# A change to a kernel

A Trainium2 kernel in raw Bass. Each change is traced through the code before it is run; then its result is given, and at the end why.

## The inputs

From the reference program:

~~~python
D_MODEL = 1024
BATCH = 1
SEQ = 2048
DEPTH = 1
DEC_BATCH = 8
DEC_SEQ = 8
PAST_LEN = 8192
PAGE_SIZE = 128
MIX_DIM = D_MODEL
SSD_D_INNER = MIX_DIM // 2
SSD_HEAD_DIM = 64
SSD_HEADS = SSD_D_INNER // SSD_HEAD_DIM
SSD_GROUPS = 2
SSD_HEADS_PER_GROUP = SSD_HEADS // SSD_GROUPS
D_STATE = 128
CONV_K = 4
CONV_DIM = SSD_D_INNER + 2 * SSD_GROUPS * D_STATE
CHUNK = 128
ATTN_DIM = MIX_DIM - SSD_D_INNER
ATTN_HEAD_DIM = 64
N_HEADS = ATTN_DIM // ATTN_HEAD_DIM
N_KV_HEADS = 2
Q_PER_KV = N_HEADS // N_KV_HEADS
KV_DIM = N_KV_HEADS * ATTN_HEAD_DIM
WINDOW = 128
N_BUCKETS = 32
MAX_EXACT = N_BUCKETS // 2
MAX_DISTANCE = 128
N_MEM = 256
CA_HEADS = 4
CA_HEAD_DIM = 128
CA_DIM = CA_HEADS * CA_HEAD_DIM
D_FF = -(-8 * D_MODEL // (3 * 256)) * 256
IN_DIM = SSD_D_INNER + CONV_DIM + SSD_HEADS + ATTN_DIM + 2 * KV_DIM
EPS = 1e-6
kernel_name = 'hymba_ssd_swa_sink_t5_xattn_step'
~~~

The reference program's inputs, by name, type and shape:

~~~text
x_prompt: float32 [1, 2048, 1024]
x_sample: float32 [8, 8, 1024]
mem_prompt: float32 [1, 256, 1024]
state_conv: float32 [1, 8, 3, 1024]
state_ssm: float32 [1, 8, 8, 64, 128]
cache_swa_k: float32 [1, 8, 128, 2, 64]
cache_swa_v: float32 [1, 8, 128, 2, 64]
cache_mem_k: float32 [1, 8, 256, 4, 128]
cache_mem_v: float32 [1, 8, 256, 4, 128]
rel_bias: float32 [32, 8]
g_mix: float32 [1, 1024]
w_in: float32 [1, 1024, 2312]
conv_w: float32 [1, 4, 1024]
conv_b: float32 [1, 1024]
dt_bias: float32 [1, 8]
a_log: float32 [1, 8]
d_skip: float32 [1, 8]
g_ssd_norm: float32 [1, 512]
sinks: float32 [1, 8]
w_out: float32 [1, 1024, 1024]
g_cross: float32 [1, 1024]
g_mem: float32 [1, 1024]
w_cq: float32 [1, 1024, 512]
w_ck: float32 [1, 1024, 512]
w_cv: float32 [1, 1024, 512]
w_co: float32 [1, 512, 1024]
g_ffn: float32 [1, 1024]
w_gate: float32 [1, 1024, 2816]
w_up: float32 [1, 1024, 2816]
w_down: float32 [1, 2816, 1024]
g_final: float32 [1024]
~~~

## The kernel

This version passes the check below. Parts that the changes do not touch are left out, as marked.

~~~python
from contextlib import ExitStack
from itertools import chain
import concourse.bass as bass
from concourse import mybir
F32 = mybir.dt.float32
F32R = mybir.dt.float32r
I32 = mybir.dt.int32
ALU = mybir.AluOpType
ACT = mybir.ActivationFunctionType
AX_X = mybir.AxisListType.X
P = 128
D = 1024
KT = D // P
SEQ = 2048
TB = 512
NBLK = SEQ // TB
C = TB // P
NB, TS = 8, 8
S = NB * TS
HS = 8
HP = 64
NST = 128
CONVD = 1024
KV = 2
QJ = 4
WIN = 128
NMEM = 256
CH = 4
DFF = 2816
FT = DFF // P
EPS = 1e-6
NEG = -1e30
COL_Z, COL_X, COL_DT, COL_Q, COL_K, COL_V = 0, 512, 1536, 1544, 2056, 2184
RING = 3
AHEAD = 2
RLEN = 383
HID = 6
PV_MIX, PV_CROSS, PV_FFN, PV_FINAL, PV_MEM, PV_CB, PV_CW, PV_SSD = 0, 8, 16, 24, 32, 40, 48, 80
PV_ROWS = 84
WIN1 = [("k", 0)]
WIN2 = [("q", 0), ("x", 0), ("x", 1), ("q", 1), ("x", 2), ("x", 3), ("q", 2), ("x", 4), ("x", 5), ("q", 3),
        ("x", 6), ("x", 7), ("z", 0)]
WIN3 = [("v", 0), ("z", 1), ("z", 2), ("z", 3)]
FIRST = [("k", 0), ("v", 0), ("q", 0), ("q", 1), ("x", 0), ("q", 2), ("x", 1), ("q", 3), ("x", 2), ("x", 3),
         ("z", 0), ("x", 4), ("x", 5), ("z", 1), ("x", 6), ("x", 7), ("z", 2), ("z", 3)]
FG = [(0, 4), (4, 8), (8, 12), (12, 16), (16, 20), (20, 22)]
FORDER = ([("gu", f) for f in range(0, 5)] + [("d", 0)] + [("gu", f) for f in range(5, 9)] + [("d", 1)]
          + [("gu", f) for f in range(9, 13)] + [("d", 2)] + [("gu", f) for f in range(13, 17)] + [("d", 3)]
          + [("gu", f) for f in range(17, 22)] + [("d", 4), ("d", 5)])
def down_panels(g):
    return 2 if g == len(FG) - 1 else 4
def ffn_steps():
    steps = []
    for kind, i in FORDER:
        if kind == "gu":
            steps += [("gate", i, 0), ("up", i, 0)]
        else:
            steps += [("down", i, n) for n in range(down_panels(i))]
    return steps
def panel_order():
# ... lines 61 to 69 stand in the diff
        if b + 1 < NBLK:
            order += [("I", b + 1, role) for role in WIN3]
        order += [("F", b, step) for step in ffn_steps()]
    return order
def panel_parts(key, w_in, w_out, w_cq, w_co, w_gate, w_up, w_down):
    def cols(w, c, n=P):
        return w[:, c:c + n].rearrange("(k p) n -> p k n", p=P)
    stage, _, i = key
    if stage == "I":
        role, j = i
        if role == "q":
            return [(P, 0, 64, cols(w_in, COL_Q + 64 * j, 64)),
                    (P, 64, 64, cols(w_in, COL_Q + 256 + 64 * j, 64))], KT, 1
        c0 = {"k": COL_K, "v": COL_V, "x": COL_X, "z": COL_Z}[role] + j * P
        return [(P, 0, P, cols(w_in, c0))], KT, 1
    if stage == "W":
        c = slice(i * P, i * P + P)
        top = w_out[0:512, c].rearrange("(k p) n -> p k n", p=P)
        att = w_out[512:1024, c].rearrange("(v j d) n -> v d j n", v=KV, j=QJ)
        return [("top", top), ("kv", att)], KT, 1
    if stage == "Q":
        return [(P, 0, P, cols(w_cq, i * P))], KT, 1
    if stage == "O":
        return [(256, 0, 256, w_co[:, i * 256:i * 256 + 256].rearrange("(k p) n -> p k n", p=P))], 4, 2
    kind, f, n = i
    if kind == "down":
        f0, f1 = FG[f]
        outs = KT // down_panels(f)
        src = w_down[f0 * P:f1 * P, n * outs * P:(n + 1) * outs * P].rearrange("(k p) n -> p k n", p=P)
        return [(outs * P, 0, outs * P, src)], f1 - f0, outs
    return [(P, 0, P, cols(w_gate if kind == "gate" else w_up, f * P))], KT, 1
def panel_dmas(slot, parts):
    out = []
    for part in parts:
        if part[0] == "top":
            out.append((slot.rearrange("p (k n) -> p k n", n=P)[:, 0:4, :], part[1]))
        elif part[0] == "kv":
            tiles = slot.rearrange("p (k n) -> p k n", n=P)
            for v in range(KV):
                out.append((tiles[64 * v:64 * v + 64, 4:8, :], part[1][v]))
        else:
            n, c0, cn, src = part
            kn = src.shape[1]
            out.append((slot[:, 0:kn * n].rearrange("p (k n) -> p k n", n=n)[:, :, c0:c0 + cn], src))
    return out
def weight_panels(w_in, w_out, w_cq, w_co):
    def cols(w, c, n=P):
        return w[:, c:c + n].rearrange("(k p) n -> p k n", p=P)
    panels = []
    for i in range(8):
        panels.append(([(0, KT, 0, P, cols(w_in, COL_X + i * P))], KT, 1))
    panels.append(([(0, KT, 0, P, cols(w_in, COL_K))], KT, 1))
    panels.append(([(0, KT, 0, P, cols(w_in, COL_V))], KT, 1))
    for j in range(QJ):
        panels.append(([(0, KT, 0, 64, cols(w_in, COL_Q + 64 * j, 64)),
                        (0, KT, 64, 64, cols(w_in, COL_Q + 256 + 64 * j, 64))], KT, 1))
    for i in range(4):
        panels.append(([(0, KT, 0, P, cols(w_in, COL_Z + i * P))], KT, 1))
    for n in range(KT):
# ... lines 129 to 131 left out
        panels.append(([(0, 4, 0, P, top), ("kv", att)], KT, 1))
    for n in range(CH):
        panels.append(([(0, KT, 0, P, cols(w_cq, n * P))], KT, 1))
    for n in range(4):
        panels.append(([("wide", w_co[:, n * 256:n * 256 + 256].rearrange("(k p) n -> p k n", p=P))], 4, 2))
    return panels
def panel_slices(slot, parts):
    tiles = slot.rearrange("p (k n) -> p k n", n=P)
    out = []
    for part in parts:
        if part[0] == "kv":
            for v in range(KV):
                out.append((tiles[64 * v:64 * v + 64, 4:8, :], part[1][v]))
        elif part[0] == "wide":
            out.append((slot.rearrange("p (k n) -> p k n", n=256), part[1]))
        else:
            k0, kn, c0, cn, src = part
            out.append((tiles[:, k0:k0 + kn, c0:c0 + cn], src))
    return out
def rsqrt(dve, v, r, t):
    dve.tensor_scalar(r.bitcast(I32), v.bitcast(I32), 1, None, ALU.arith_shift_right)
    dve.drain()
    dve.tensor_scalar(r.bitcast(I32), r.bitcast(I32), -1.0, float(0x5F3759DF), ALU.mult, ALU.add)
    dve.drain()
    for _ in range(3):
        dve.scalar_tensor_tensor(t, r, -0.5, r, ALU.mult, ALU.mult)
        dve.drain()
        dve.tensor_tensor(t, t, v, ALU.mult)
        dve.drain()
        dve.scalar_tensor_tensor(r, t, 1.5, r, ALU.add, ALU.mult)
        dve.drain()
def build(nc, x_prompt, x_sample, mem_prompt, state_conv, state_ssm, cache_swa_k, cache_swa_v,
          cache_mem_k, cache_mem_v, rel_bias, g_mix, w_in, conv_w, conv_b, dt_bias, a_log, d_skip,
          g_ssd_norm, sinks, w_out, g_cross, g_mem, w_cq, w_ck, w_cv, w_co, g_ffn, w_gate, w_up, w_down,
          g_final, bucket_onehot, row_mask,
          y_prompt, y_sample, p_conv, p_ssm, p_swa_k, p_swa_v, p_mem_k, p_mem_v,
          s_conv, s_ssm, s_swa_k, s_swa_v):
    w_in, w_out, w_cq, w_ck, w_cv, w_co = (w[0] for w in (w_in, w_out, w_cq, w_ck, w_cv, w_co))
    w_gate, w_up, w_down = w_gate[0], w_up[0], w_down[0]
    bias_rows = nc.dram_tensor("bias_rows", [HS, RLEN], F32)
    xT_dram = nc.dram_tensor("xT_dram", [P, KT, SEQ], F32)
    r_dram = nc.dram_tensor("r_dram", [SEQ], F32)
    kmh_dram = nc.dram_tensor("kmh_dram", [P, CH * NMEM], F32)
    kml_dram = nc.dram_tensor("kml_dram", [P, CH * NMEM], F32)
    vm_dram = nc.dram_tensor("vm_dram", [P, 2 * CH * P], F32)
    order = panel_order()
    NPAN = len(order)
    pos = {key: n for n, key in enumerate(order)}
    panels = [panel_parts(key, w_in, w_out, w_cq, w_co, w_gate, w_up, w_down) for key in order]
    first_out = [0]
    for p in panels:
        first_out.append(first_out[-1] + p[2])
    NOUT = first_out[-1]
    first_dma = {}
    on_slot = [0] * RING
    for n, (parts, _, _) in enumerate(panels):
        on_slot[n % RING] += sum(KV if part[0] == "kv" else 1 for part in parts)
        first_dma[n] = on_slot[n % RING]
    def out_of(stage, b, i, m=0):
        return first_out[pos[(stage, b, i)]] + m
    bank_of, ev_engine, ev_count = [], [], []
    counts = {"A": 0, "D": 0}
    turn = 0
    for n, (stage, b, i) in enumerate(order):
        for m in range(panels[n][2]):
            if stage == "W" and i in (2, 3):
                bank_of.append(2 + i)
            else:
                bank_of.append(6 + turn % 2)
                turn += 1
            by_act = (stage == "I" and i[0] in ("v", "z")) or (stage == "F" and i[0] == "gate")
            eng = "A" if by_act else "D"
            counts[eng] += 1
            ev_engine.append(eng)
            ev_count.append(counts[eng])
    before_on_bank = {}
    latest = {}
    for o in range(NOUT):
        if bank_of[o] >= 6 and bank_of[o] in latest:
            before_on_bank[o] = latest[bank_of[o]]
        latest[bank_of[o]] = o
    XR = 4
    x_tiles, x_before = [], []
    for b in range(NBLK):
        w0 = pos[("W", b, 0)]
        if b == 0:
            use = [(i, "n", i) for i in range(KT)]
        else:
            use = [(0, "n", 0), (1, "n", 1), (1, "n", 2), (2, "r", 0), (2, "r", 1), (3, "r", 2), (3, "r", 3),
                   (3, "n", 3)]
            use += [t for i in range(4, KT) for t in ((i, "r", i), (i, "n", i))]
        use = [t for t in use if t[1] == "r" or b + 1 < NBLK]
        for j, (_, kind, i) in enumerate(use):
            x_tiles.append((kind, b + (kind == "n"), i))
            x_before.append(w0 + (5 if b == 0 else 4) if j < XR else min(w0 + use[j - XR][0] + 6, NPAN))
    x_index = {t: n for n, t in enumerate(x_tiles)}
    def x_uses(n):
        return 16 * (n // XR + 1)
    with ExitStack() as whole:
        def sb(name, shape, dt=F32, scope=whole):
            return scope.enter_context(nc.sbuf_tensor(name, shape, dt))
        G = whole.enter_context(nc.psum_tensor("G", [P, 6, 512], F32))
        L = whole.enter_context(nc.psum_tensor("L", [P, 2, 512], F32))
        ident = sb("ident", [P, P])
        ones = sb("ones", [P, P])
        tri_le = sb("tri_le", [P, P])
        tri_gt = sb("tri_gt", [P, P])
        pv = sb("pv", [P, PV_ROWS])
        dtb = sb("dtb", [P, HS])
        nega = sb("nega", [P, HS])
        dsk = sb("dsk", [P, HS])
        snk = sb("snk", [P, HS])
        wdt = sb("wdt", [P, KT, HS])
        small = sb("small", [P, 12, 16])
        diag = sb("diag", [P, TB])
        def bank(i):
            return G[:, i, :] if i < 6 else L[:, i - 6, :]
        def g_of(row, i):
            return pv[:, row + i:row + i + 1]
        phase_count = [0]
        def clear(sems):
            nums = sorted(x.num for x in sems)
            cuts = [0] + [i for i in range(1, len(nums)) if nums[i] != nums[i - 1] + 1] + [len(nums)]
# ... lines 255 to 295 left out
        w_raw = at("w_raw", O_RAW, [P, RING, D])
        w_hi = at("w_hi", O_HI, [P, RING, D], F32R)
        w_lo = at("w_lo", O_LO, [P, RING, D], F32R)
        hT = at("hT", O_H, [P, KT, TB])
        xin = at("xin", O_H, [P, 2, D])
        xout = at("xout", O_H + 8192, [P, 2, KT, P])
        xT0 = at("xT0", O_A, [P, KT, TB])
        xin0 = at("xin0", O_B, [P, C, D])
# ... lines 304 to 337 left out
        yout = at("yout", O_M, [P, 2, D])
# ... lines 339 to 365 left out
        mem = at("mem", O_A + 16384, [P, 2, D])
# ... lines 367 to 381 left out
        names = ([f"w_in{r}" for r in range(RING)] + [f"xt_in{r}" for r in range(XR)]
                 + ["hi_ready", "lo_ready", "lin_out", "ev_A", "ev_D", "made", "consts", "pv_in", "par_in", "params", "pvt", "rowt", "rsb",
# ... lines 384 to 387 left out
                    "n1_t", "n1_h", "n1_l", "n2_h", "n2_l", "n3_t", "n3_h", "n3_l",
# ... lines 389 to 442 left out
        def r_group(dve, g):
            dve.wait_ge(s["x_sq"], 4 * g + 4)
            cols = slice(4 * g, 4 * g + 4)
            dve.tensor_scalar(rx[:, 2, cols], ssx[:, cols], 1.0 / D, EPS, ALU.mult, ALU.add)
# ... lines 447 to 452 left out
        piece_index = {piece: n for n, piece in enumerate(PIECES)}
        SSD_BEATS = 19
        EXTRA = [[] for _ in range(SSD_BEATS)]
        for i in range(3 * C):
            EXTRA[3 * (i // 2) + 2 * (i % 2) if i < 2 else 3 * (i // 2) + 1 + i % 2].append(("x", C + i))
        for i, piece in enumerate(PIECES[4:]):
            EXTRA[1 + i].append(piece)
# ... lines 460 to 532 left out
        def memory_norm(dve):
            dve.wait_ge(s["ssq"], 2)
            v, r, t = small[:, 1, 0:2], small[:, 2, 0:2], small[:, 3, 0:2]
            dve.tensor_scalar(v, small[:, 0, 0:2], 1.0 / D, EPS, ALU.mult, ALU.add)
# ... lines 537 to 541 left out
        with main as blk:
# ... lines 543 to 551 left out
            def _(sp):
                def load_panel(n):
                    if n >= RING:
                        sp.wait_ge(s["lo_ready"], n - RING + 1)
                    for dst, src in panel_dmas(w_raw[:, n % RING, :], panels[n][0]):
                        sp.dma_start(dst, src).then_inc(s[f"w_in{n % RING}"], 16)
                def load_x_tile(t):
                    kind, b, i = x_tiles[t]
                    if t >= XR:
# ... lines 561 to 563 left out
                        else:
                            sp.wait_ge(s["ev_D"], ev_count[out_of("W", b0, i0)])
# ... lines 566 to 592 left out
                for n in range(NPAN):
# ... lines 594 to 600 left out
                    for b in range(NBLK):
                        w0 = pos[("W", b, 0)]
# ... lines 603 to 639 left out
                        if 1 <= b < NBLK - 1 and n == pos[("F", b - 1, STEPS[12])]:
# ... lines 641 to 660 left out
            def _(pool):
# ... lines 662 to 678 left out
                for n in range(NPAN):
                    if n == pos[("W", 0, 2)]:
# ... lines 681 to 685 left out
                    w = panels[n][1] * panels[n][2] * P
# ... lines 687 to 690 left out
            def _(act):
                def round_panel(n):
                    if n >= NPAN:
                        return
                    act.wait_ge(s[f"w_in{n % RING}"], 16 * first_dma[n])
                    if n >= RING:
                        act.wait_ge(s["lin_out"], first_out[n - RING + 1])
                    w = panels[n][1] * panels[n][2] * P
                    act.activation(w_hi[:, n % RING, 0:w], w_raw[:, n % RING, 0:w], ACT.Copy)\
                       .then_inc(s["hi_ready"], 1)
# ... lines 701 to 703 left out
                def square(b, j, n, out):
                    i = KT * (3 * b + j) + n
                    act.wait_ge(s["ev_D"], ev_count[out])
# ... lines 707 to 709 left out
                def in_slot(b, n, role):
                    round_panel(n + AHEAD)
                    kind, j = role
                    o = first_out[n]
                    if kind == "x":
# ... lines 715 to 719 left out
                        act.activation(T2[:, j % 2, :], bank(bank_of[o]), ACT.Identity, bias=g_of(PV_CB, j),
                                       scale=g_of(PV_CW + 24, j)).then_inc(s["cacc0"], 1)
                    elif kind == "z":
                        act.wait_ge(s["lin_out"], o + 1)
                        act.activation(zs[:, j, :], bank(bank_of[o]), ACT.Silu).then_inc(s["ev_A"], 1)
                    elif kind == "v":
                        act.wait_ge(s["lin_out"], o + 1)
                        act.activation(vT[:], bank(bank_of[o]), ACT.Copy).then_inc(s["ev_A"], 1)
                    elif kind == "k":
# ... lines 729 to 732 left out
                        act.activation(k_h[:, WIN:WIN + TB], bank(bank_of[o]), ACT.Copy).then_inc(s["k_hi"], 1)
                    elif kind == "q":
                        act.wait_ge(s["lin_out"], o + 1)
                        act.activation(q_h[:, j, :], bank(bank_of[o]), ACT.Copy, scale=64 ** -0.5)\
                           .then_inc(s["q_hi"], 1)
                def silu_x(b, j):
                    if b == 0 and j == 0:
                        act.wait_ge(s["rows_out"], 16)
                    act.wait_ge(s["ev_D"], ev_count[out_of("I", b, ("x", j))])
                    act.activation(xbc[:, j, :], T2[:, j % 2, :], ACT.Silu).then_inc(s["x_silu"], 1)
                def window(b, roles, after=None, beats=None):
                    late = None
                    for role in roles:
                        in_slot(b, pos[("I", b, role)], role)
# ... lines 747 to 862 left out
                         (PV_SSD, 4, g_ssd_norm[0].rearrange("(t p) -> t p", p=P))]
                for row, rows, src in loads:
                    act.dma_start(pvrow[row:row + rows, :], src).then_inc(s["pv_in"], 16)
                for c in range(C):
                    x_chunk_act(act, c)
                act.wait_ge(s["par_in"], 128)
                act.activation(alog[:], alog[:], ACT.Exp).then_inc(s["params"], 1)
                for n in range(AHEAD):
                    round_panel(n)
                for i in range(KT):
                    norm1_hi(0, i)
                window(0, FIRST[0:3])
                for i in range(4):
                    extra_act(act, ("bias", i))
                values(0)
                window(0, FIRST[3:4])
                over = attention(0)
                window(0, FIRST[4:], over, BEATS)
                assert next(over, "done") == "done"
                dt_rows(0)
                act.wait_ge(s["mem_in"], 16)
                for c in range(2):
                    act.activation(T2[:].rearrange("p a n -> p (a n)"), mem[:, c, :], ACT.Square,
                                   accum_out=small[:, 0, c:c + 1]).then_inc(s["ssq"], 1)
                    act.drain()
                for beat, _ in enumerate(ssd(0)):
                    for e in EXTRA[beat]:
                        extra_act(act, e)
                act.wait_ge(s["scratch_out"], 80)
                for b in range(NBLK):
                    more = b + 1 < NBLK
                    for n in range(KT):
                        round_panel(pos[("W", b, n)] + AHEAD)
                        if b == 0:
                            ready, ahead = [n], [n]
                        else:
                            ready = {0: [], 1: [], 2: [0, 1], 3: [2, 3]}.get(n, [n])
                            ahead = {0: [0], 1: [1, 2], 2: []}.get(n, [n])
                            if n in (1, 2):
                                put_y(b - 1, 2 * n - 2)
                                put_y(b - 1, 2 * n - 1)
                        for i in ready:
                            square(b, 0, i, out_of("W", b, i))
                            act.activation(xa_h[:, i, :], hT[:, i, :], ACT.Copy, scale=g_of(PV_CROSS, i))\
                               .then_inc(s["n2_h"], 1)
# ... lines 908 to 917 stand in the diff
                            act.wait_ge(s["y_out1"], 32 * b)
                        act.activation(cq_h[:, n, :], T2[:, n % 2, :], ACT.Copy).then_inc(s["cq_hi"], 1)
                    act.wait_ge(s["lin_out"], out_of("Q", b, CH - 1) + 1)
                    act.dma_start(km_h[:].bitcast(F32), kmh_dram.ap().rearrange("p (h m) -> p h m", h=CH)).then_inc(s["km_in"], 16)
                    act.dma_start(km_l[:].bitcast(F32), kml_dram.ap().rearrange("p (h m) -> p h m", h=CH)).then_inc(s["km_in"], 16)
                    act.dma_start(vm[:], vm_dram.ap().rearrange("p (c n) -> p c n", c=2)).then_inc(s["km_in"], 16)
                    over = cross(b)
                    if more:
                        window(b + 1, WIN2, over)
                    for _ in over:
                        pass
                    for n in range(4):
                        round_panel(pos[("O", b, n)] + AHEAD)
                        for m in range(2):
                            square(b, 1, 2 * n + m, out_of("O", b, n, m))
                    if more:
                        in_slot(b + 1, pos[("I", b + 1, ("v", 0))], ("v", 0))
                        in_slot(b + 1, pos[("I", b + 1, ("z", 1))], ("z", 1))
                        for i in range(4):
                            norm3_hi(b, i)
                        in_slot(b + 1, pos[("I", b + 1, ("z", 2))], ("z", 2))
                        for i in range(4, KT):
                            norm3_hi(b, i)
                        in_slot(b + 1, pos[("I", b + 1, ("z", 3))], ("z", 3))
                        dt_rows(b + 1)
                        values(b + 1)
                        mix = chain(ssd(b + 1), attention(b + 1))
                    else:
                        for i in range(KT):
                            norm3_hi(b, i)
                        mix = iter(())
                    def round_hidden(f):
                        act.wait_ge(s["ev_D"], ev_count[out_of("F", b, ("up", f, 0))])
                        act.activation(hid_h[:, f % HID, :], sg[:, f % 3, :], ACT.Copy).then_inc(s["hid_hi"], 1)
                    late = None
                    for p, step in enumerate(STEPS):
                        kind, f, m = step
                        n = pos[("F", b, step)]
                        round_panel(n + AHEAD)
                        if late is not None:
                            round_hidden(late)
                            late = None
                        if kind == "gate":
                            o = first_out[n]
                            act.wait_ge(s["lin_out"], o + 1)
                            if f >= 3:
                                act.wait_ge(s["hid_lo"], FT * b + f - 2)
                            act.activation(sg[:, f % 3, :], bank(bank_of[o]), ACT.Silu).then_inc(s["ev_A"], 1)
                        elif kind == "up":
                            late = f
                        elif f == len(FG) - 1:
                            for i in range(4):
                                square(b, 2, 4 * m + i, first_out[n] + i)
# ... lines 971 to 977 left out
            def _(dve):
                def norm1_t(b, i):
                    out = xt[:, n_slot(b, i), :]
                    if b == 0:
                        if i >= XR:
                            dve.wait_ge(s["n1_l"], i - XR + 1)
                        src = xT0[:, i, :]
                    else:
                        t = x_index[("n", b, i)]
                        dve.wait_ge(s[f"xt_in{t % XR}"], x_uses(t))
                        if i == 0:
                            dve.wait_ge(s["rb_in"], 16 * b)
                        src = out
                    dve.scalar_tensor_tensor(out, src, g_of(PV_MIX, i), RB, ALU.mult, ALU.mult).then_inc(s["n1_t"], 1)
                def norm1_lo(b, i):
                    dve.wait_ge(s["n1_h"], KT * b + i + 1)
                    dve.tensor_tensor(xb_l[:, i, :], xt[:, n_slot(b, i), :], xb_h[:, i, :].bitcast(F32), ALU.subtract)\
                       .then_inc(s["n1_l"], 1)
# ... lines 996 to 1004 left out
                def token_rsqrt(b, j):
                    dve.wait_ge(s["tok"], 3 * b + j + 1)
                    v, r, t = small[:, 1, 0:C], small[:, 2, 0:C], small[:, 3, 0:C]
                    dve.tensor_scalar(v, G[:, 5, 0:C], 1.0 / D, EPS, ALU.mult, ALU.add)
                    dve.drain()
                    rsqrt(dve, v, r, t)
                    return r
                def diagonal(r):
                    for c in range(C):
                        last = dve.tensor_scalar(diag[:, c * P:c * P + P], ident[:], r[:, c:c + 1], None, ALU.mult)
                    last.then_inc(s["diag_done"], 1)
# ... lines 1016 to 1019 left out
                def in_slot(b, n, role):
                    kind, j = role
                    o = first_out[n]
                    src = bank(bank_of[o])
# ... lines 1024 to 1055 left out
                def window(b, roles, after=None, beats=None):
                    for role in roles:
                        if role[0] == "x" and role[1] >= 2:
                            dve.wait_ge(s["x_silu"], KT * b + role[1] - 1)
                        in_slot(b, pos[("I", b, role)], role)
# ... lines 1061 to 1246 left out
                def final_r(b):
                    token_rsqrt(b, 2)
# ... lines 1249 to 1253 left out
                diagonal(rx[:, 1, 0:C])
# ... lines 1255 to 1259 left out
                for i in range(KT):
                    norm1_t(0, i)
                    if i >= 1:
                        norm1_lo(0, i - 1)
                norm1_lo(0, KT - 1)
                dve.tensor_copy(wdt16[:, :, 0:HS], wdt[:])
                dve.drain()
                dve.tensor_tensor(wdt16[:, :, HS:2 * HS], wdt[:], wdt16[:, :, 0:HS].bitcast(F32), ALU.subtract)
                dve.wait_ge(s["params"], 1)
                dve.tensor_scalar(nega[:], alog[:], -1.0, None, ALU.mult)
                dve.tensor_tensor(stack8[:], ident[0:2 * HS, 0:HS], ident[0:2 * HS, HS:2 * HS], ALU.add)
                window(0, FIRST[0:4])
                dve.wait_ge(s["piece_ev"], 4)
                over = attention(0)
                window(0, FIRST[4:], over, BEATS)
                assert next(over, "done") == "done"
                for beat, _ in enumerate(ssd(0)):
                    if beat == 0:
                        memory_norm(dve)
                    for e in EXTRA[beat]:
                        extra_dve(dve, beat, e)
                dve.wait_ge(s["x_out0"], 16 * (2 * NBLK - 2))
                dve.wait_ge(s["x_out1"], 16 * (2 * NBLK - 2))
                dve.wait_ge(s["scratch_out"], 80)
                for b in range(NBLK):
                    more = b + 1 < NBLK
                    if b >= 1:
                        final_r(b - 1)
                    for n in range(KT):
                        if b == 0:
                            ready, ahead = [n], [n]
                        else:
                            ready = {0: [], 1: [], 2: [0, 1], 3: [2, 3]}.get(n, [n])
                            ahead = {0: [0], 1: [1, 2], 2: []}.get(n, [n])
                        for i in ready:
                            o = out_of("W", b, i)
                            if b == 0:
                                src = xT0[:, i, :]
                            else:
                                t = x_index[("r", b, i)]
                                dve.wait_ge(s[f"xt_in{t % XR}"], x_uses(t))
                                src = xt[:, t % XR, :]
                            dve.wait_ge(s["lin_out"], o + 1)
                            if b >= 1 and i == 0:
                                dve.wait_ge(s["y_t"], C * b)
                            dve.tensor_tensor(hT[:, i, :], bank(bank_of[o]), src, ALU.add)\
# ... lines 1306 to 1312 stand in the diff
                            dve.wait_ge(s["n2_h"], KT * b + i + 1)
# ... lines 1314 to 1326 stand in the diff
                        dve.tensor_tensor(cq_l[:, n, :], T2[:, n % 2, :], cq_h[:, n, :].bitcast(F32), ALU.subtract)\
                           .then_inc(s["cq_lo"], 1)
                    for n in range(CH):
                        o = out_of("Q", b, n)
                        dve.wait_ge(s["lin_out"], o + 1)
                        if n >= 2:
                            dve.wait_ge(s["cq_lo"], CH * b + n - 1)
                        dve.scalar_tensor_tensor(T2[:, n % 2, :], bank(bank_of[o]), P ** -0.5, RB, ALU.mult, ALU.mult)\
                           .then_inc(s["ev_D"], 1)
                        if n >= 1:
                            query_rest(n - 1)
                    query_rest(CH - 1)
                    over = cross(b)
                    if more:
                        window(b + 1, WIN2, over)
                    for _ in over:
                        pass
                    for n in range(KT):
                        o = out_of("O", b, n // 2, n % 2)
                        dve.wait_ge(s["lin_out"], o + 1)
                        dve.tensor_tensor(hT[:, n, :], bank(bank_of[o]), hT[:, n, :], ALU.add).then_inc(s["ev_D"], 1)
                        if n >= 1:
                            sum_squares(b, 1, n - 1)
                    sum_squares(b, 1, KT - 1)
                    diagonal(token_rsqrt(b, 1))
                    row_back(b, 1)
                    for i in range(KT):
                        norm3_t(b, i)
                        if i >= 1:
                            norm3_lo(b, i - 1)
                    norm3_lo(b, KT - 1)
                    mix = chain(ssd(b + 1), attention(b + 1)) if more else iter(())
                    def rest_hidden(f):
                        dve.wait_ge(s["hid_hi"], FT * b + f + 1)
                        dve.tensor_tensor(hid_l[:, f % HID, :], sg[:, f % 3, :], hid_h[:, f % HID, :].bitcast(F32),
                                          ALU.subtract).then_inc(s["hid_lo"], 1)
                    late = None
                    for p, step in enumerate(STEPS):
                        kind, f, m = step
                        o0 = first_out[pos[("F", b, step)]]
                        if late is not None:
                            rest_hidden(late)
                            late = None
                        if kind == "up":
                            dve.wait_ge(s["ev_A"], ev_count[out_of("F", b, ("gate", f, 0))])
                            dve.wait_ge(s["lin_out"], o0 + 1)
                            dve.tensor_tensor(sg[:, f % 3, :], sg[:, f % 3, :], bank(bank_of[o0]), ALU.mult)\
                               .then_inc(s["ev_D"], 1)
                            late = f
                        elif kind == "down":
                            outs = KT // down_panels(f)
                            for i in range(outs):
                                n, o = m * outs + i, o0 + i
                                dve.wait_ge(s["lin_out"], o + 1)
                                dve.tensor_tensor(hT[:, n, :], bank(bank_of[o]), hT[:, n, :], ALU.add)\
# ... lines 1382 to 1393 left out
            def _(pe):
                def multiply(n, rhs, each_k=None):
                    pe.wait_ge(s["lo_ready"], n + 1)
                    kn, outs = panels[n][1], panels[n][2]
                    for m in range(outs):
                        o = first_out[n] + m
                        if o in before_on_bank:
                            p = before_on_bank[o]
                            pe.wait_ge(s["ev_" + ev_engine[p]], ev_count[p])
                        acc = bank(bank_of[o])
                        for k in range(kn):
                            if each_k is not None and m == 0:
                                each_k(k)
                            c0 = (k * outs + m) * P
                            wh = w_hi[:, n % RING, c0:c0 + P]
                            wl = w_lo[:, n % RING, c0:c0 + P]
                            rh, rl = rhs(k)
                            pe.matmul(acc, wh, rh, start=(k == 0), stop=False)
                            pe.matmul(acc, wl, rh, start=False, stop=False)
                            last = pe.matmul(acc, wh, rl, start=False, stop=(k == kn - 1))
                        last.then_inc(s["lin_out"], 1)
                def a_rhs(k):
# ... lines 1416 to 1420 left out
                def token_sums(b, j):
                    pe.wait_ge(s["sqsum_done"], KT * (3 * b + j + 1))
                    for c in range(C):
                        last = pe.matmul(G[:, 5, c:c + 1], sqsum[:, c * P:c * P + P], ones[:, 0:1], start=True, stop=True)
                    last.then_inc(s["tok"], 1)
                def norm_rows(b, j):
                    pe.wait_ge(s["diag_done"], 2 * b + j + 2)
                    pe.matmul(G[:, 4, :], ones[:], diag[:], start=True, stop=True).then_inc(s["rb"], 1)
                def project(b, role):
                    first = (lambda k: pe.wait_ge(s["n1_l"], KT * b + k + 1)) if role == ("k", 0) else None
                    multiply(pos[("I", b, role)], b_rhs, first)
# ... lines 1432 to 1436 left out
                def values(b):
                    pe.wait_ge(s["ev_A"], ev_count[out_of("I", b, ("v", 0))])
# ... lines 1439 to 1441 left out
                def ssd(b):
# ... lines 1443 to 1452 left out
                    for i, left in enumerate((tri_le, tri_gt, ones)):
# ... lines 1454 to 1456 left out
                    for c in range(C):
# ... lines 1458 to 1490 left out
                        if c == 0:
                            pe.wait_ge(s["ev_A"], ev_count[out_of("I", b, ("z", 3))])
# ... lines 1493 to 1507 left out
                def attention(b):
# ... lines 1509 to 1513 left out
                    for u in range(9):
# ... lines 1515 to 1525 left out
                        if u < 8:
# ... lines 1527 to 1529 left out
                            if b == 0 and c == 0:
                                pe.wait_ge(s["ev_D"], ev_count[out_of("I", 0, ("q", 2 * jp + 1))])
# ... lines 1532 to 1588 left out
                            last.then_inc(s["xo"], 1)
                        yield
                def turn_y(b, c):
                    pe.wait_ge(s["gf"], KT * (b + 1))
                    if c >= 2:
                        pe.wait_ge(s["y_ev"], C * b + c - 1)
                    for i in range(KT):
                        last = pe.transpose(G[:, 2 * (c % 2) + i // 4, (i % 4) * P:(i % 4) * P + P],
                                            hT[:, i, c * P:c * P + P], ident[:])
                    last.then_inc(s["y_t"], 1)
                pe.wait_ge(s["consts"], 2)
                for c in range(C):
                    x_chunk_pe(pe, c)
                pe.wait_ge(s["pv_in"], 128)
                pe.transpose(G[:, 5, 0:PV_ROWS], pvrow[:], ident[0:PV_ROWS, 0:PV_ROWS]).then_inc(s["pvt"], 1)
                pe.wait_ge(s["par_in"], 128)
                pe.matmul(L[0:HS, 0, 0:RLEN], table[:], onehot[:], start=True, stop=True).then_inc(s["rowt"], 1)
                norm_rows(0, -1)
                pe.wait_ge(s["rsb"], 1)
                over = attention(0)
                for n, role in enumerate(FIRST):
                    project(0, role)
                    if n == 2:
                        for i in range(4):
                            extra_pe(pe, ("bias", i))
                        values(0)
                    if n >= 4:
                        for _ in range(BEATS[role[0]]):
                            next(over, None)
                assert next(over, "done") == "done"
                pe.wait_ge(s["att_lo"], 8)
                dt_project(0)
                for beat, _ in enumerate(ssd(0)):
                    for e in EXTRA[beat]:
                        extra_pe(pe, e)
                pe.wait_ge(s["x_ev"], 4 * NBLK)
                pe.wait_ge(s["piece_ev"], len(PIECES))
                for b in range(NBLK):
                    more = b + 1 < NBLK
                    pe.wait_ge(s["yt_lo"], 4 * (b + 1))
                    pe.wait_ge(s["att_lo"], 8 * (b + 1))
                    for n in range(KT):
                        multiply(pos[("W", b, n)], w_rhs)
                        if b >= 1:
                            if n == 0:
                                token_sums(b - 1, 2)
# ... lines 1635 to 1648 stand in the diff
                            project(b + 1, role)
                            next(over, None)
                    for _ in over:
                        pass
                    pe.wait_ge(s["o_lo"], C * (b + 1))
                    for n in range(4):
                        multiply(pos[("O", b, n)], o_rhs)
                    if more:
                        project(b + 1, ("v", 0))
                    token_sums(b, 1)
                    if more:
                        project(b + 1, ("z", 1))
                    norm_rows(b, 1)
                    if more:
                        project(b + 1, ("z", 2))
                        project(b + 1, ("z", 3))
                        dt_project(b + 1)
                        values(b + 1)
                    mix = chain(ssd(b + 1), attention(b + 1)) if more else iter(())
                    for p, step in enumerate(STEPS):
                        kind, f, m = step
                        n = pos[("F", b, step)]
                        if kind == "down":
                            f0 = FG[f][0]
                            def hid_rhs(k):
                                return hid_h[:, (f0 + k) % HID, :], hid_l[:, (f0 + k) % HID, :]
                            first = (lambda k: pe.wait_ge(s["hid_lo"], FT * b + f0 + k + 1)) if m == 0 else None
                            multiply(n, hid_rhs, first)
                        else:
                            first = (lambda k: pe.wait_ge(s["n3_l"], KT * b + k + 1)) if p == 0 else None
                            multiply(n, a_rhs, first)
                        if p >= 1:
                            next(mix, None)
                    for _ in mix:
                        pass
                token_sums(NBLK - 1, 2)
                for c in range(C):
                    turn_y(NBLK - 1, c)
        clear(s.values())
        stream.close()
        ktail = at("ktail", O_A, [P, P])
        ctail = at("ctail", O_A + 512, [3, D])
        stail = at("stail", O_A + 4608, [P, 4, P])
        with Phase(["kt", "ct", "stt", "ktsb", "ctsb", "stsb", "out_done"]) as (b, e):
            @b.tensor
            def _(pe):
# ... lines 1695 to 1724 left out
        panels = weight_panels(w_in, w_out, w_cq, w_co)
        NPAN = len(panels)
        first_out = [sum(p[2] for p in panels[:n]) for n in range(NPAN + 1)]
# ... lines 1728 to 1732 left out
        for n, (parts, _, _) in enumerate(panels):
# ... lines 1734 to 1738 left out
        wS = sb("wS", [P, SR, D], scope=group)
# ... lines 1740 to 1745 left out
        def s_load(sp, a, z):
            for n in range(a, min(z, NPAN)):
                if n >= SR:
                    sp.wait_ge(sstream["lin_out"], first_out[n - SR + 1])
                for dst, src in panel_slices(wS[:, n % SR, :], panels[n][0]):
                    sp.dma_start(dst, src).then_inc(sstream[f"w_in_slot{n % SR}"], 16)
        def s_multiply(pe, n, x, free):
            pe.wait_ge(sstream[f"w_in_slot{n % SR}"], 16 * sslot[n])
            kn, outs = panels[n][1], panels[n][2]
            for m in range(outs):
                o = first_out[n] + m
# ... lines 1757 to 1765 left out
        def s_norm_dve(dve, s, tag, row, out):
# ... lines 1767 to 1770 left out
            dve.tensor_scalar(v, G[0:S, 5, 0:1], 1.0 / D, EPS, ALU.mult, ALU.add)
# ... lines 1772 to 1804 left out
        with ExitStack() as tmp:
            xin = sb("xinS", [S, D], scope=tmp)
            rawS = sb("rawS", [P, 8, NB, 3 + TS], scope=tmp)
            convS = sb("convS", [P, 8, S], scope=tmp)
            scrow = sb("scrow", [3 * NB, D], scope=tmp)
            lastS = sb("lastS", [P, 8, NB * 3], scope=tmp)
            lrow = sb("lrow", [3 * NB, D], scope=tmp)
# ... lines 1812 to 2241 left out
        with ExitStack() as tmp:
# ... lines 2243 to 2248 left out
            O_OUT, O_CQ, O_CO = (first_out[n] for n in (PAN_OUT, PAN_CQ, PAN_CO))
            FC = [(c, min(c + 512, DFF)) for c in range(0, DFF, 512)]
            NFC = len(FC)
            hrow = sb("hrow", [S, D], scope=tmp)
            grow = sb("grow", [S, D], scope=tmp)
# ... lines 2254 to 2256 left out
            junkF = sb("junkF", [S, D], scope=tmp)
            nrm = sb("nrm", [S, 4], scope=tmp)
            yoS = sb("yoS", [S, D], scope=tmp)
            pieces, piece_of = [], {}
            def add_piece(key, src, k):
                piece_of[key] = len(pieces)
                pieces.append((src, k))
# ... lines 2264 to 2283 left out
            with Phase(["h1", "h2", "h3", "kt", "kev", "qzero", "q", "sc", "cmax", "cexp", "pn", "pt", "ptev",
# ... lines 2285 to 2288 left out
                def _(sp):
                    sp.dma_start(grow[:], bass.AP(tensor=g_final.tensor, offset=0, ap=[[0, S], [1, D]]))\
                      .then_inc(s["grow_in"], 16)
                    s_load(sp, PAN_OUT + SR, PAN_FFN)
                    for n in range(len(pieces)):
                        if n < PR:
                            sp.wait_ge(sstream["lin_out"], first_out[PAN_FFN - SR + 2 * n + 2])
# ... lines 2296 to 2331 left out
                def _(dve):
# ... lines 2333 to 2379 left out
                    dve.tensor_scalar(nrm[:, 1:2], nrm[:, 0:1], 1.0 / D, EPS, ALU.mult, ALU.add)
# ... lines 2381 to 2501 left out
def kernel(**inputs):
# ... lines 2503 to 2509 left out
    for name in _INS + ["bucket_onehot", "row_mask"]:
# ... lines 2511 to 2513 left out
        args.append(nc.dram_tensor(f"in_{name}_dram", a.shape, _mybir.dt.from_np(a.dtype), kind="ExternalInput").ap())
    for i, shape in enumerate(_OUTS):
        args.append(nc.dram_tensor(f"out_{i}_dram", shape, _mybir.dt.float32, kind="ExternalOutput").ap())
# ... lines 2517 to 2519 left out
~~~

## The check

Each version is built for the chip and then run in the instruction-level simulator with its race detector on. The run must end, and the outputs must be finite and agree with the reference within bounds. A version can fail by a data race, a semaphore race, a deadlock, NaN or inf, wrong values, a read of memory that it has not written, or a refusal by the build. The simulator fills memory that was never written with NaN and refuses most reads of bytes that still belong to an earlier tile.

## Change 1, to the kernel above

~~~diff
--- before.py
+++ after.py
@@ -61,9 +61,10 @@
     order = [("I", 0, role) for role in FIRST]
     for b in range(NBLK):
         order += [("W", b, n) for n in range(KT)]
+        order += [("Q", b, 0)]
         if b + 1 < NBLK:
             order += [("I", b + 1, role) for role in WIN1]
-        order += [("Q", b, n) for n in range(CH)]
+        order += [("Q", b, n) for n in range(1, CH)]
         if b + 1 < NBLK:
             order += [("I", b + 1, role) for role in WIN2]
         order += [("O", b, n) for n in range(4)]
@@ -908,10 +909,12 @@
                         if more:
                             for i in ahead:
                                 norm1_hi(b + 1, i)
+                    round_panel(pos[("Q", b, 0)] + AHEAD)
                     if more:
                         window(b + 1, WIN1)
                     for n in range(CH):
-                        round_panel(pos[("Q", b, n)] + AHEAD)
+                        if n >= 1:
+                            round_panel(pos[("Q", b, n)] + AHEAD)
                         act.wait_ge(s["ev_D"], ev_count[out_of("Q", b, n)])
                         if n == 0 and b >= 1:
                             act.wait_ge(s["y_out0"], 32 * b)
@@ -1306,7 +1309,7 @@
                                .then_inc(s["ev_D"], 1)
                             if i >= 1:
                                 sum_squares(b, 0, i - 1)
-                        if more:
+                        if more and n < KT - 1:
                             for i in ahead:
                                 norm1_t(b + 1, i)
                         for i in ready:
@@ -1314,13 +1317,16 @@
                             dve.scalar_tensor_tensor(xa_l[:, i, :], hT[:, i, :], g_of(PV_CROSS, i),
                                                      xa_h[:, i, :].bitcast(F32), ALU.mult, ALU.subtract)\
                                .then_inc(s["n2_l"], 1)
-                        if more:
+                        if more and n < KT - 1:
                             for i in ahead:
                                 norm1_lo(b + 1, i)
                     sum_squares(b, 0, KT - 1)
                     if more:
+                        norm1_t(b + 1, KT - 1)
+                        norm1_lo(b + 1, KT - 1)
+                    diagonal(token_rsqrt(b, 0))
+                    if more:
                         window(b + 1, WIN1)
-                    diagonal(token_rsqrt(b, 0))
                     row_back(b, 0)
                     def query_rest(n):
                         dve.wait_ge(s["cq_hi"], CH * b + n + 1)
@@ -1635,14 +1641,15 @@
                             elif n in (1, 2):
                                 turn_y(b - 1, 2 * n - 2)
                                 turn_y(b - 1, 2 * n - 1)
+                    if not more:
+                        token_sums(b, 0)
+                    multiply(pos[("Q", b, 0)], a_rhs, lambda k: pe.wait_ge(s["n2_l"], KT * b + k + 1))
                     if more:
+                        token_sums(b, 0)
                         project(b + 1, WIN1[0])
-                    token_sums(b, 0)
-                    for n in range(CH):
-                        first = (lambda k: pe.wait_ge(s["n2_l"], KT * b + k + 1)) if n == 0 else None
-                        multiply(pos[("Q", b, n)], a_rhs, first)
-                        if n == 0:
-                            norm_rows(b, 0)
+                    norm_rows(b, 0)
+                    for n in range(1, CH):
+                        multiply(pos[("Q", b, n)], a_rhs)
                     over = cross(b)
                     if more:
                         for role in WIN2:
~~~

### Trace

1. The diff, hunk by hunk.
- Hunk 1, `panel_order`: `("Q", b, 0)` moves ahead of `("I", b+1, ("k",0))`. This shifts `pos`, ring slots, `first_out`, `bank_of`, `before_on_bank` and `ev_count` for these two panels.
- Hunk 2, ScalarE: `round_panel(pos[("Q", b, 0)] + AHEAD)` moves ahead of `window(b + 1, WIN1)`. It touches `w_hi`, `hi_ready`, `lin_out`.
- Hunk 3, VectorE: `norm1_t` is skipped at `n == 7`. It touches `xt`, `RB`, `n1_t`.
- Hunk 4, VectorE: `norm1_t(b+1, 7)` and `norm1_lo(b+1, 7)` follow `sum_squares(b, 0, 7)`; `diagonal(token_rsqrt(b, 0))` moves before `window(b + 1, WIN1)`. It touches `n1_l`, `tok`, `diag_done`, bank 5, `ev_D`.
- Hunk 5, TensorE: the order becomes Q0, `token_sums`, k, `norm_rows`, Q1 to Q3. It touches banks 4 to 7, `lin_out`, `tok`, `rb`.

2. Positions for b = 0. `FIRST` has 18 roles, so positions 0 to 17; W0 to W7 are 18 to 25. The new order gives Q0 = 26, k of block 1 = 27, Q1 to Q3 = 28 to 30. Before the change k was 26 and Q0 was 27. Each of these panels has one output, so the output index equals the position. TensorE issues 26, 27, 28, 29, 30 in this order, which matches `lin_out` counting one per output.

3. Banks. `bank_of.append(6 + turn % 2)` except W2 and W3, which take banks 4 and 5. Positions 0 to 17 use turns 0 to 17. W0 has turn 18 (bank 6), W1 19 (7), W4 20 (6), W5 21 (7), W6 22 (6), W7 23 (7). Then Q0 has turn 24 (bank 6), k 25 (bank 7), Q1 26 (bank 6), Q2 27 (bank 7). So `before_on_bank` is Q0→W6, k→W7, Q1→Q0, Q2→k, Q3→Q1.

4. What `ev_count` assumes. `ev_count.append(counts[eng])` numbers evacuations in panel order. `by_act` holds only for v, z and gate, so k and all Q outputs are engine "D". In `FIRST` the roles v and z0 to z3 are "A", five of 18, so 13 are "D". W0 to W7 get 14 to 21. In the new order Q0 gets 22, k gets 23, Q1 24, Q2 25, Q3 26. Every wait on `ev_D` means a given output only if VectorE increments `ev_D` in this same order.

5. The order of increments on VectorE. After the W loop the new code runs `diagonal(token_rsqrt(b, 0))`, then `window(b + 1, WIN1)`, then `row_back(b, 0)`, then the loop `for n in range(CH)` whose `scalar_tensor_tensor(T2[:, n % 2, :], bank(bank_of[o]), P ** -0.5, RB, ...)` carries `.then_inc(s["ev_D"], 1)`. The body of the VectorE `in_slot` is left out (lines 1024 to 1055). The table of step 4 counts k as one "D" evacuation, and `multiply` waits on `ev_count` of later outputs, so the passing code must add one to `ev_D` for k; the printed VectorE code handles k only in that `window` call. The k evacuation therefore comes before the Q0 evacuation in the queue, and the Trainium skill, page "PSUM — Partial Sum Buffer", states that the VectorE queue is strict FIFO. Does the count still match? The k evacuation brings `ev_D` to 22, and the Q0 evacuation brings it to 23. The table holds the opposite assignment: 22 for Q0, 23 for k.

6. ScalarE's wait for Q0. `act.wait_ge(s["ev_D"], ev_count[out_of("Q", b, n)])` at n = 0 waits for 22. That value arrives with the k evacuation. ScalarE then runs `act.activation(cq_h[:, n, :], T2[:, n % 2, :], ACT.Copy)`, a read of `T2[:, 0, :]`. For b = 0 the `y_out` waits are skipped by `b >= 1`, and those concern output DMAs in any case. The VectorE write of `T2[:, 0, :]` sits behind `row_back(0, 0)` and `dve.wait_ge(s["lin_out"], o + 1)`. ScalarE's earlier waits are `round_panel(28)` (`lin_out` ≥ 26), `round_panel(29)` (`lin_out` ≥ 27) and the k slot; none comes from the Q0 evacuation. The read of `T2[:, 0, :]` and VectorE's write of it have no ordering edge.

7. TensorE's wait for bank 6. `multiply(28)` for Q1 finds `p = before_on_bank[28] = 26` and waits `ev_D` ≥ `ev_count[26]` = 22. The k evacuation meets it. Q1's first matmul, `start=(k == 0)`, then writes bank 6 while VectorE has not yet read Q0 from bank 6. The other waits on the way are `lo_ready` ≥ 29 and `diag_done` ≥ 2 in `norm_rows(0, 0)`; `diagonal` precedes the k slot on VectorE, so it says nothing about the Q0 read. VectorE's read needs `row_back`, which follows `norm_rows` on TensorE, and Q1 is the very next TensorE work. The same page warns that two engines on one bank and quadrant at once collide, and a later read would see Q1's data. A TensorE write and a VectorE read of bank 6 are left unordered.

8. Is there a cycle that stops the run before these accesses? ScalarE `round_panel(28)` needs `lin_out` ≥ `first_out[26]` = 26, W7 done; `square(0, 0, 7)` was issued earlier. Q0 needs `lo_ready` ≥ 27 (panel 26, rounded in the W loop at n = 6), `ev_D` ≥ 20 and `n2_l` up to 8, all produced in the W loops. `token_sums(0, 0)` needs `sqsum_done` ≥ 8 from `sum_squares(0, 0, 7)`. k needs `n1_l` up to 16: VectorE's `norm1_t(1, 7)` follows `sum_squares(0, 0, 7)`, whose waits are left out; ScalarE's `norm1_hi(1, 7)` follows `square(0, 0, 7)` in its own queue, so the chain runs forward. `token_rsqrt` waits `tok` ≥ 1, given before k. `norm_rows` then has `diag_done` = 2. No printed wait points backward, and both accesses of steps 6 and 7 are reached in block 0.

9. The other moved items. `token_sums` writes `G[:, 5, c:c + 1]`, the bank of W3; VectorE's read of W3 precedes `sum_squares(b, 0, 7)`, whose `sqsum_done` gates the write. `norm1_t(b+1, 7)` reads `RB` and still stands before `row_back(b, 0)` in the VectorE queue. Q2's wait for k's bank 7 asks for 23, which arrives after the k evacuation; it is late but safe. No operand changes engine or memory, and no space grows.

10. Middle and last trips. For b = 1 and 2 `more` holds and the same swap of two counts recurs. For b = 3 there is no k panel, the order W7, Q0, Q1 is unchanged, and the counts agree.

11. Weighing. No build refusal and no printed deadlock stand before block 0's Q stage. There the wait for 22 is met by one definite increment, the k evacuation, so the semaphore itself is consistent; it guards the wrong event. On every schedule this leaves `T2[:, 0, :]` (ScalarE read, VectorE write) and bank 6 (TensorE write, VectorE read) without order. Wrong query values would follow, but the detector should report the unordered access first. The forecast is a data race, resting on k's `ev_D` increment lying in the VectorE `window` call.

Verdict before the run: it fails with a data race (chance of passing: 4 in 100).

### Result

The version failed with a data race.

~~~text
PsumBankConflict: PSUM bank conflict (core 0): DVE READ(L) and the earlier PE WRITE(L) both use PSUM bank 6, partitions 0-31, and nothing orders them: the earlier instruction is PE instruction #1275 and engine DVE is only synchronized with PE instructions through #1271.
Prior Instruction I-10929 :  PE Matmult out=[dt.float32@L_set:[[1024, 128], [1, 512]]] in=[dt.float32r@xa_h_57_set+512:[[4096, 128], [1, 512]], dt.float32r@w_hi_50_set+1152:[[3072, 128], [1, 128]]] start_tensor_calc=False stop_tensor_calc=False tile_size=(128, 128) tile_position=(0, 0) 
Current Instruction I-6130 : DVE TensorScalarPtr wait:S[m_lin_out]>=27 out=[dt.float32@T2_92_set:[[1024, 128], [1, 512]]] in=[dt.float32@L_set:[[1024, 128], [1, 512]], 0.08838834764831845, dt.float32@diag_set:[[512, 128], [1, 512]]] op0=AluOpType.mult reverse0=False op1=AluOpType.mult reverse1=False apply_transpose=False is_tensor_scalar_addr=False is_scalar_tensor_tensor=True is_tensor_tensor_scan=False negate_second_output=False  update:S[m_ev_D]++1
  Fil
~~~

## Trying a fix

Step 7 found it: the DVE read waiting `m_lin_out` >= 27 evacuates Q0; PE #1275 on bank 6, `w_hi` offset 1152, is Q1. Steps 5 and 6 share the fault. Swapping the two `ev_count` entries cures every such wait and keeps the changed queue orders.

~~~diff
--- before.py
+++ after.py
@@ -206,4 +206,7 @@
             ev_engine.append(eng)
             ev_count.append(counts[eng])
+    for b in range(1, NBLK):
+        oq, ok = out_of("Q", b - 1, 0), out_of("I", b, ("k", 0))
+        ev_count[oq], ev_count[ok] = ev_count[ok], ev_count[oq]
     before_on_bank = {}
     latest = {}
~~~

In block 0, k now holds 22 and Q0 23, as VectorE increments. Q1 and ScalarE wait for 23, Q2 for 22; blocks 1 and 2 match, and block 3 has no pair. The wait for 23 needs `row_back`, fed by `norm_rows`, which TensorE issues before Q1, so no cycle appears. Left-out position hooks on SP or hidden buffer reuse around the moved `diagonal` remain the risk. Chance of passing: 86 in 100.

The patched version passed the check.

The pass fits an `ev_count` that names the outputs in the order in which VectorE increments `ev_D`; k's own increment stands in left-out lines, and the patched version was not run on a chip. The patch cures the fault: Q1's wait of 23 is met by Q0's own evacuation. It adds no instruction and keeps every queue order of the change. The cure of `T2` rests on the same count, as no run reported that race.

## Why change 1 failed

The deciding rule comes from the code: `ev_count` numbers evacuations in panel order, so a threshold names the right event only if VectorE increments `ev_D` in that order. Before the change the k panel stood first both in `panel_order` and in the VectorE queue, which kept the two in step.

A chip would be harmed (not run): Q1 can overwrite Q0's unread result, and the Trainium skill, page "PSUM — Partial Sum Buffer", says that two engines on one bank and quadrant at once raise a collision error with wrong reads.

The trace in hindsight. Steps 4, 5 and 7 decided it. Step 5 inferred k's `ev_D` increment from left-out lines, the doubt kept open in step 11; the pass after a swap of exactly these two counts supports it. Step 7 assumed from left-out lines that `row_back` waits on `norm_rows`. Step 8 rested on the unprinted waits of `sum_squares`; the failing run reached the Q0 read with no deadlock, and the patched version ran to its end. The `T2` race of step 6 was not reported by the run.

To carry over. When a change reorders the list from which semaphore thresholds are numbered, write out the order in which each engine's code really increments that semaphore and compare it with the table, entry by entry. Then check which event meets each wait that frees a PSUM bank or a buffer.
